# A change to a kernel

A Trainium2 kernel in raw Bass. Each change is traced through the code before it is run; then its result is given, and at the end why.

## The inputs

From the reference program:

~~~python
D_MODEL = 1024
BATCH = 1
SEQ = 1024
DEPTH = 2
ML_HEADS = 4
ML_DK = 64
ML_DV = 128
ML_CHUNK = 64
CONV_K = 4
GLA_HEADS = 4
GLA_DK = 64
GLA_DV = 128
GLA_CHUNK = 64
GLA_LOWRANK = 16
GLA_TAU = 16.0
ML_QK_W = ML_HEADS * ML_DK
ML_V_W = ML_HEADS * ML_DV
GLA_QK_W = GLA_HEADS * GLA_DK
GLA_V_W = GLA_HEADS * GLA_DV
AB_SPLITS = (2 * ML_QK_W, ML_V_W, ML_V_W, ML_HEADS, ML_HEADS, GLA_QK_W, GLA_QK_W, GLA_V_W, GLA_V_W, GLA_LOWRANK)
AB_IN = sum(AB_SPLITS)
AB_OUT = ML_V_W + GLA_V_W
SWA_Q_HEADS = 16
SWA_KV_HEADS = 2
SWA_HEAD_DIM = 64
SWA_GROUP = SWA_Q_HEADS // SWA_KV_HEADS
WINDOW = 128
ROT_DIM = SWA_HEAD_DIM // 4
ROPE_THETA = 500000.0
QKV_W = (SWA_Q_HEADS + 2 * SWA_KV_HEADS) * SWA_HEAD_DIM
N_GROUPS = 4
EXPERTS_PER_GROUP = 8
N_EXPERTS = N_GROUPS * EXPERTS_PER_GROUP
TOP_K = 2
D_FF_EXPERT = 512
MOE_BLOCK = 128
EPS = 1e-6
kernel_name = "hybrid_mlstm_gla_swa_hmoe"
F32 = jnp.float32
~~~

The reference program's inputs, by name, type and shape:

~~~text
x: float32 [1, 1024, 1024]
positions: int32 [1, 1024]
mix_norm: float32 [2, 1024]
ffn_norm: float32 [2, 1024]
final_norm: float32 [1024]
ab_w_in: float32 [1, 1024, 3096]
ab_conv_w: float32 [1, 4, 512]
ab_conv_b: float32 [1, 512]
ml_igate_b: float32 [1, 4]
ml_fgate_b: float32 [1, 4]
ml_head_norm: float32 [1, 512]
gla_w_lr_up: float32 [1, 16, 256]
gla_gate_b: float32 [1, 256]
gla_head_norm: float32 [1, 512]
ab_w_out: float32 [1, 1024, 1024]
swa_w_qkv: float32 [1, 1024, 1280]
swa_b_qkv: float32 [1, 1280]
swa_sinks: float32 [1, 16]
swa_w_o: float32 [1, 1024, 1024]
swa_b_o: float32 [1, 1024]
router_group_w: float32 [2, 1024, 4]
router_group_b: float32 [2, 4]
router_expert_w: float32 [2, 1024, 32]
router_expert_b: float32 [2, 32]
expert_w_gate: float32 [2, 32, 1024, 512]
expert_w_up: float32 [2, 32, 1024, 512]
expert_w_down: float32 [2, 32, 512, 1024]
~~~

## The kernel

This version passes the check below. Parts that the changes do not touch are left out, as marked.

~~~python
from contextlib import ExitStack
import concourse.bass as bass
from concourse import mybir
F32 = mybir.dt.float32
F32R = mybir.dt.float32r
I32 = mybir.dt.int32
U32 = mybir.dt.uint32
ALU = mybir.AluOpType
ACT = mybir.ActivationFunctionType
AX = mybir.AxisListType
ds = bass.ds
P = 128
BANK = 512
# ... lines 14 to 18 left out
GLA_CHUNK = 64
GLA_TAU = 16.0
Q_HEADS, KV_HEADS, HEAD_DIM, WINDOW = 16, 2, 64, 128
# ... lines 22 to 24 left out
N_EXPERTS = N_GROUPS * PER_GROUP
# ... lines 26 to 41 left out
    def sb(self, name, shape, dtype=F32):
        return self.ctx.enter_context(self.nc.sbuf_tensor(f"{self.prefix}_{name}", shape, dtype))
# ... lines 44 to 57 left out
class Routing:
    def __init__(self, mem):
        self.hot, self.top = mem.sb("hot", [P, 2, 2, N_EXPERTS]), mem.sb("top", [P, 8, 8])
# ... lines 61 to 73 stand in the diff
    groups = logits[:, t, 0:GROUP_COLS]
    v.max(R.group_top, groups)
    dve.drain()
    v.max_index(R.group_at, R.group_top, groups)
# ... lines 78 to 82 left out
def choose_last(v, dve, c, R, t):
# ... lines 84 to 87 left out
    v.tensor_tensor(R.hot[:, t % 2], bc(c["iota"][:, 0:N_EXPERTS], 1, 2), bc(R.chosen_at[:, 0:2], 2, N_EXPERTS), ALU.is_equal)
# ... lines 89 to 107 left out
def mark_hot(v, dve, c, R, t, marked):
    for k in range(2):
        v.tensor_scalar(R.slot_hot[:, k], c["iota"][:], R.slot[:, k:k + 1], None, ALU.is_equal)
    for k in range(2):
        last = v.scalar_tensor_tensor(R.block_hot[:, k], bc(c["iota"][:, 0:LEVELS], 2, N_EXPERTS), R.level[:, k:k + 1], bc(R.valued[:, k], 1, LEVELS), ALU.is_equal, ALU.mult)
# ... lines 113 to 122 left out
    return last
def take_entries(v, R, t, entered):
# ... lines 125 to 138 stand in the diff
    return mem.sb(f"{name}_hi", shape, F32R), mem.sb(f"{name}_lo", shape, F32R)
class FirstExpert:
    def __init__(self, mem, layer):
        self.hi_ready = mem.sem(f"first{layer}_hi_ready")
        self.gathered = [mem.sem(f"first{layer}_gathered{j}") for j in range(2)]
# ... lines 144 to 154 left out
def experts(nc, keeper, c, A, layer, R, logits, weight, w_rows, u_rows, y_rows, raw, raw_ready, over, after, ahead):
    E, UNITS, RAW, SPLIT = N_EXPERTS, 12, len(raw), 4
# ... lines 157 to 160 left out
    with ExitStack() as ctx:
        mem = Memory(nc, ctx, f"exp{layer}", keeper)
# ... lines 163 to 193 left out
        gathered, scattered = ahead.gathered, [mem.sem(f"scattered{j}") for j in range(2)]
        lo_ready = [mem.sem(f"lo_ready{s}") for s in range(SPLIT)]
        unit_done, x_turned_s, x_hi_s, x_cols_s, silu_done, hid_ready, hid_turned_s, hid_hi_s, hid_cols_s, y_copied, y_free = (
# ... lines 197 to 230 left out
        def gpsimd(pool):
            pool.sem_inc(y_free, 1)
            def scatter(e):
                pool.wait_ge(y_copied, e + 2)
                pool.indirect_dma_start(y_rows, bass.IndirectOffsetOnAxis(ap=rows_y[:, e:e + 1], axis=0), y[e % 2][:], None,
                                        bounds_check=2047, oob_is_err=False).then_inc(scattered[e % 2], 16)
            def make_hot(pool, j):
                for t in range(8):
                    nc.gpsimd.tensor_scalar(hots[j][:, t], c["iota"][:], tokens[:, j, t:t + 1], None, ALU.is_equal).then_inc(hot_made, 1)
            def finish(e):
                pool.wait_ge(scattered[e % 2], 16 * (e // 2) + 16 + 16 * kept * (e % 2))
# ... lines 242 to 280 left out
        def tensor(pe):
# ... lines 282 to 286 left out
                    last = nc.tensor.transpose(x_turned[:, k], x_rows[j][:, k * P:(k + 1) * P], c["ident"][:])
                last.then_inc(x_turned_s, 1)
            def multiply(unit, x_parts, k0, K, outs, first, last_unit):
# ... lines 290 to 293 left out
                for k in range(K):
                    for n, out in enumerate(outs):
                        cols = slice(n * BANK, (n + 1) * BANK)
# ... lines 297 to 317 left out
                    last = nc.tensor.transpose(hid_turned[:, k], hid[:, k * P:(k + 1) * P], c["ident"][:])
# ... lines 319 to 321 left out
                nc.tensor.transpose(x_turned[:, k % 4], c["ident"][:], c["ident"][:])
# ... lines 323 to 325 left out
                    last = nc.tensor.transpose(x_turned[:, k], x_rows[0][:, k * P:(k + 1) * P], c["ident"][:])
# ... lines 327 to 350 left out
                    nc.tensor.transpose(x_turned[:, k % 4], c["ident"][:], c["ident"][:])
# ... lines 352 to 421 left out
        def vector(dve):
# ... lines 423 to 484 left out
            dve.sem_inc(y_copied, 1)
            make_lo((0, 3))
            if not weighted:
                v.tensor_scalar(hot[:, 0], c["iota"][:], tokens[:, 0, 0:1], None, ALU.is_equal)
# ... lines 489 to 519 left out
        def until_last_rows(engine, halves=2):
            engine.wait_ge(last_made, halves)
        def multiply_last(t, outs, first, halves=(0, 1)):
            for out, half in zip(outs, halves):
                cols = row_halves[half]
# ... lines 525 to 527 left out
        def until_kept_rows(engine):
            engine.wait_ge(hot_made, 8 * kept)
            engine.wait_ge(kept_made, 2)
# ... lines 531 to 535 left out
        def until_rows_turned(engine):
            engine.wait_ge(x_turned_s, E)
        def until_rows_stored(engine):
            engine.wait_ge(scattered[0], 16 * ((E - kept + 1) // 2))
            engine.wait_ge(scattered[1], 16 * (E // 2) + (16 if weighted else 0))
        def until_all_stored(engine):
            engine.wait_ge(scattered[1], 16 * (E // 2) + 16)
        def until_last_unit(engine, u):
            engine.wait_ge(unit_done, done_count((last_pair, u)))
        def until_slot_read(engine, s):
            u = {0: 2, 1: 3, 2: 4, 3: 5, 4: 6, 5: 7}[s]
            engine.wait_ge(lo_ready[split_slot((0, u))], lo_count((last_pair, u)))
# ... lines 548 to 553 left out
def experts_over(nc, keeper, c, A, layer, R, u_rows, y_rows):
# ... lines 555 to 558 left out
    with ExitStack() as ctx:
        mem = Memory(nc, ctx, f"over{layer}", keeper)
# ... lines 561 to 564 left out
        mem.sb("pad", [P, 7 * BANK])
        gate, down = mem.sb("gate", [P, 8, BANK]), mem.sb("down", [P, 4, 1024])
# ... lines 567 to 575 stand in the diff
                    first()
                with engine.Fori(0, LEVELS - 1) as level:
                    with engine.If(count > level):
                        with engine.Fori(0, E) as e:
# ... lines 580 to 582 left out
                engine.wait_ge(s["ended"], 1)
        def sync(sp):
            def body(b, e):
                sp.wait_ge(s["y_made"], b + 1)
                for dst, src in ((gate, w_gate), (up, w_up), (down, w_down)):
                    sp.dma_start(dst[:], src[ds(e, 1)].rearrange("e p k n -> p (e k) n")).then_inc(s["weights"], 16)
            each_block(sp, body)
        def gpsimd(pool):
            def clear():
                nc.gpsimd.memset(x_rows[:], 0.0)
                pool.sem_inc(s["stored"], 1)
                pool.drain()
            def end():
                pool.sem_inc(s["ended"], 1)
            def body(b, e):
                nc.gpsimd.tensor_copy(idx_u[:], R.rows_u[:, ds(b + E, 1)])
                pool.drain()
                pool.indirect_dma_start(x_rows[:], None, u_rows, bass.IndirectOffsetOnAxis(ap=idx_u[:], axis=0),
                                        bounds_check=1023, oob_is_err=False).then_inc(s["gathered"], 16)
                pool.wait_ge(s["y_copied"], b + 1)
                nc.gpsimd.tensor_copy(idx_y[:], R.rows_y[:, ds(b + E, 1)])
                pool.drain()
                pool.indirect_dma_start(y_rows, bass.IndirectOffsetOnAxis(ap=idx_y[:], axis=0), y[:], None,
                                        bounds_check=2047, oob_is_err=False).then_inc(s["scattered"], 16)
                pool.wait_ge(s["scattered"], 16 * b + 16)
                pool.sem_inc(s["stored"], 1)
            each_block(pool, body, clear, end)
        def tensor(pe):
            pe.sem_inc(s["y_made"], 1)
            def body(b, e):
                pe.wait_ge(s["gathered"], 16 * b + 16)
                for k in range(8):
                    last = nc.tensor.transpose(x_turned[:, k], x_rows[:, k * P:(k + 1) * P], c["ident"][:])
                last.then_inc(s["x_turned_"], 1)
                pe.wait_ge(s["x_cols_"], b + 1)
                pe.wait_ge(s["weights"], 48 * b + 48)
# ... lines 619 to 621 left out
                last.then_inc(s["multiplied"], 1)
                pe.wait_ge(s["hid_"], b + 1)
                for k in range(4):
                    last = nc.tensor.transpose(hid_turned[:, k], hid[:, k * P:(k + 1) * P], c["ident"][:])
                last.then_inc(s["hid_turned_"], 1)
                pe.wait_ge(s["hid_cols_"], b + 1)
# ... lines 628 to 631 left out
                last.then_inc(s["y_made"], 1)
            each_block(pe, body)
        def scalar(act):
            def body(b, e):
                act.wait_ge(s["multiplied"], b + 1)
                nc.scalar.activation(silu[:], gate_out[:], ACT.Silu).then_inc(s["silued"], 1)
                act.wait_ge(s["y_made"], b + 2)
                act.wait_ge(s["stored"], b + 1)
# ... lines 640 to 645 stand in the diff
                    last = nc.vector.tensor_copy(x_cols[:, 4 * half:4 * half + 4], x_turned[:, 4 * half:4 * half + 4])
                last.then_inc(s["x_cols_"], 1)
                dve.wait_ge(s["silued"], b + 1)
                nc.vector.tensor_tensor(hid[:], silu[:], up_out[:], ALU.mult).then_inc(s["hid_"], 1)
                dve.wait_ge(s["hid_turned_"], b + 1)
                nc.vector.tensor_copy(hid_cols[:], hid_turned[:]).then_inc(s["hid_cols_"], 1)
# ... lines 652 to 655 left out
def load_first_units(sp, A, layer, raw, raw_ready, slots=range(6)):
    for m, (name, e) in enumerate((("expert_w_gate", 0), ("expert_w_up", 0), ("expert_w_gate", 1))):
        src = A[name][layer, e].rearrange("(p a k) n -> a p k n", p=P, a=2)
        for half in range(2):
            s = 2 * m + half
            if s not in slots:
# ... lines 662 to 690 left out
def make_constants(nc, mem, A):
    c = {}
    for name, shape, dt in (
# ... lines 694 to 700 stand in the diff
        ("lr_up", [LR_LOW + LOWRANK + 1, GLA_HEADS * DK], F32), ("router_b", [P, 2, ROUTED], F32),
    ):
# ... lines 703 to 708 left out
    for name, src, n in params:
        row_loads.append((slice(at, at + n), src.rearrange("(k p) -> k p", p=P)))
# ... lines 711 to 756 left out
def layer0(nc, c, A, h, row_loads, const_loads, logits, router, gate_rows, u_rows, R, raw_ring, ring_ready, ahead):
    T, SLOTS, RAW, UNITS = 8, 3, 3, 9
    with ExitStack() as ctx:
        ahead.place(nc, 0, None)
        mem = Memory(nc, ctx, "l0")
# ... lines 762 to 781 left out
        slots = mem.sb("slots", [P, SLOTS, 1024])
# ... lines 783 to 787 left out
        gain_row, r_cols = mem.sb("gain_row", [P, 1024]), mem.sb("r_cols", [P, 8, P])
# ... lines 789 to 794 left out
        rows, junk = [gqk[:, j] for j in range(2)], gqk[:, 2]
# ... lines 796 to 800 left out
        chunks = lambda x: x.rearrange("p (k n) -> p k n", n=P)
        heads = lambda x: x.rearrange("p (h t) -> p h t", h=4)
        small = lambda name, n=4: mem.sb(name, [P, T, n])
# ... lines 804 to 814 left out
        root, scale, square = mem.sb("root", [P, T]), mem.sb("scale", [P, T]), c["causal_add"]
# ... lines 816 to 827 left out
        counted = bank(1)[:, 0:N_EXPERTS]
# ... lines 829 to 846 left out
        x_ready, raw_ready, w_ready, gates_ready, x_back, stored, gates_kept = ([mem.sem(f"{n}{j}") for j in range(k)] for n, k in (
# ... lines 848 to 858 left out
        with nc.Block() as block:
            @block.sync
            def _(sp):
# ... lines 862 to 877 left out
                sp.wait_ge(s["filled"], 1)
# ... lines 879 to 892 left out
                def load_gates(t):
                    if t < SLOTS:
                        sp.wait_ge(s["unit_done"], 7 * (N // 8 - 1) + 2 * t + 2)
                    sp.dma_start(slots[:, t % SLOTS], gate_rows[t * P:(t + 1) * P, :]).then_inc(gates_ready[t % SLOTS], 16)
                def load_x_again(t):
                    sp.wait_ge(s["rows_gated"], t + 1)
                    sp.dma_start(slots[:, t % SLOTS], x_tiles[t]).then_inc(x_back[t % SLOTS], 16)
# ... lines 900 to 907 left out
                load_w(7)
                sp.dma_start(gain_row[:], broadcast_row(A["ffn_norm"][0], P)).then_inc(s["gain_ready"], 16)
# ... lines 910 to 917 stand in the diff
                        load_x_again(t + 2)
                    if t + SLOTS < T:
                        sp.wait_ge(stored[t % SLOTS], 16 * (t // SLOTS + 1))
                        load_gates(t + SLOTS)
# ... lines 922 to 925 left out
                for j, n in enumerate((3, 3, 2)):
                    sp.wait_ge(stored[j], 16 * n)
                sp.wait_ge(s["consts_ready"], 16 * len(const_loads))
            @block.gpsimd
            def _(pool):
# ... lines 931 to 936 left out
                pool.sem_inc(s["filled"], 1)
# ... lines 938 to 957 left out
                def end_keys(t):
                    by_chunk = lambda x: x.rearrange("p a (c t) -> p a c t", t=GLA_CHUNK)
# ... lines 960 to 967 left out
                    for a in range(2):
                        last = g.tensor_tensor(by_chunk(k_end[t % 2][:])[:, a], by_chunk(gqk[:, 2:4, span(t)])[:, a], bc(g_exp[:, a, 2 * t:2 * t + 2], 2, GLA_CHUNK), ALU.mult)
# ... lines 970 to 973 left out
                pool.wait_ge(s["router_ready"], 32)
# ... lines 975 to 980 stand in the diff
                g.memset(ahead.x_rows[1][:], 0.0)
                pool.drain()
            @block.tensor
            def _(pe):
                mm = nc.tensor.matmul
                pe.wait_ge(s["filled"], 1)
                def early_turns(n):
                    for k in range(n):
                        nc.tensor.transpose(bank(3)[:, (k % 4) * P:(k % 4 + 1) * P], c["ident"][:], c["ident"][:])
# ... lines 990 to 995 left out
                        last = nc.tensor.transpose(x_turned[t % 2][:, k], rows[t % 2][:, k * P:(k + 1) * P], c["ident"][:])
# ... lines 997 to 1042 left out
                        last = nc.tensor.transpose(if_turned[:, t], small_cols[rows_, span(t)], c["ident"][rows_, rows_])
# ... lines 1044 to 1060 left out
                        last = nc.tensor.transpose(bank(6 + t % 2)[:, span(head)], bc(r[:, t, head], 1, P), c["ident"][:])
# ... lines 1062 to 1101 left out
                        nc.tensor.transpose(C_[:, a * P:(a + 1) * P], qk[:, 2 + a, span(t)], c["ident"][:])
                    for a in range(2):
                        last = nc.tensor.transpose(C_[:, 256 + a * P:256 + (a + 1) * P], k_end[t % 2][:, a], c["ident"][:])
# ... lines 1105 to 1109 left out
                        last = nc.tensor.transpose(C_[:, j * P:(j + 1) * P], prob[:, j * P:(j + 1) * P], c["ident"][:])
# ... lines 1111 to 1183 left out
                        last = nc.tensor.transpose(out_bank(u, half)[:, (k % 4) * P:(k % 4 + 1) * P], h[:, u, k * P:(k + 1) * P], c["ident"][:])
# ... lines 1185 to 1217 left out
                        last = nc.tensor.transpose(row_bank(u, half)[:, (k % 4) * P:(k % 4 + 1) * P], h[:, u, k * P:(k + 1) * P], c["ident"][:])
# ... lines 1219 to 1293 left out
                def idle_turns(n):
                    for k in range(n):
                        nc.tensor.transpose(ODD[:, (k % 4) * P:(k % 4 + 1) * P], c["ident"][:], c["ident"][:])
# ... lines 1297 to 1335 left out
                nc.tensor.transpose(bank(0)[:, 0:60], channel_rows, c["ident"][0:60, 0:60]).then_inc(s["by_channel_turned"], 1)
# ... lines 1337 to 1376 left out
            def _(act):
# ... lines 1378 to 1457 left out
                a.activation(lexp[:], lexp[:], ACT.Ln, bias=1.0).then_inc(s["gates_log"], 1)
                a.activation(z_log, z_log, ACT.Ln, bias=1.0).then_inc(s["z_logged"], 1)
# ... lines 1460 to 1518 left out
                def squares(t):
# ... lines 1520 to 1523 left out
                    for head in range(4):
                        a.activation(square[:], value(t, 0, head * DV, (head + 1) * DV), ACT.Square, bias=shift[:, t, head:head + 1],
                                     accum_out=spread[:, t, head:head + 1])
                        act.drain()
                    a.activation(rstd[:, t], spread[:, t], ACT.Sqrt, bias=c["eps"][:], scale=1.0 / DV).then_inc(s["spread_done"], 1)
# ... lines 1529 to 1538 left out
                def out_high(u, half):
# ... lines 1540 to 1542 left out
                    a.activation(o_hi[:, 4 * half:4 * half + 4], chunks(out_bank(u, half)), ACT.Copy).then_inc(s["o_hi_made"], 1)
                def h_root(u):
                    act.wait_ge(s["h_made"], 2 * u + 2)
                    a.activation(slots[:, u % SLOTS], h[:, u], ACT.Square, accum_out=c["sums"][:, u:u + 1])
                    act.drain()
                    a.activation(root[:, u:u + 1], c["sums"][:, u:u + 1], ACT.Sqrt, bias=c["eps"][:], scale=1.0 / 1024).then_inc(s["h_rooted"], 1)
                def router_cols(u, half):
                    act.wait_ge(s["r_turned"], 2 * u + half + 1)
# ... lines 1551 to 1559 stand in the diff
                for t in range(T):
                    u, w = t - 2, t - 3
# ... lines 1562 to 1565 left out
                    if w >= 0:
                        h_root(w)
                        router_cols(w, 1)
# ... lines 1569 to 1587 left out
                    if u >= 0:
                        router_cols(u, 0)
# ... lines 1590 to 1592 left out
                h_root(T - 3)
                router_cols(T - 3, 1)
                router_cols(T - 2, 0)
                out_high(T - 1, 0)
                out_high(T - 1, 1)
# ... lines 1598 to 1605 stand in the diff
                    act.wait_ge(ring_ready[u], 16)
                    a.activation(ahead.w_hi[u][:], raw_ring[u][:], ACT.Copy).then_inc(ahead.hi_ready, 1)
            @block.vector
            def _(dve):
                v = nc.vector
                flat = lambda x: x[:].rearrange("p t h -> p (t h)")
                def rows_of(t):
                    dve.wait_ge(s["rooted"], t + 1)
                    v.reciprocal(scale[:, t:t + 1], root[:, t:t + 1])
# ... lines 1615 to 1841 left out
                def out_low(u, half):
                    part = slice(4 * half, 4 * half + 4)
                    dve.wait_ge(s["o_hi_made"], 2 * u + half + 1)
                    v.tensor_tensor(o_lo[:, part], chunks(out_bank(u, half)), o_hi[:, part].bitcast(F32), ALU.subtract).then_inc(s["o_lo_made"], 1)
                def residual(u, b):
                    dve.wait_ge(s["o_made"], 2 * u + b + 1)
                    dve.wait_ge(x_back[u % SLOTS], 16 * (u // SLOTS + 1))
                    part = slice(b * BANK, (b + 1) * BANK)
                    v.tensor_tensor(h[:, u, part], sum_bank(u, b), slots[:, u % SLOTS, part], ALU.add).then_inc(s["h_made"], 1)
                def gate_rows_of(t):
                    dve.wait_ge(s["rows_scaled"], t + 1)
                    dve.wait_ge(gates_ready[t % SLOTS], 16 * (t // SLOTS + 1))
                    v.tensor_tensor(h[:, t], h[:, t], slots[:, t % SLOTS], ALU.mult).then_inc(s["rows_gated"], 1)
                def scale_of(u):
                    dve.wait_ge(s["h_rooted"], u + 1)
                    last = v.reciprocal(scale[:, u:u + 1], root[:, u:u + 1])
# ... lines 1858 to 1860 left out
                def normed_rows(u):
                    if u == 0:
                        dve.wait_ge(s["gain_ready"], 16)
                    by_chunk = lambda x: x.rearrange("p (q k) -> p k q", k=8)
                    v.scalar_tensor_tensor(chunks(slots[:, u % SLOTS]), by_chunk(h[:, u]), scale[:, u:u + 1], by_chunk(gain_row[:]), ALU.mult, ALU.mult)\
                        .then_inc(s["r_rows_made"], 1)
                by_chunk = lambda x: x.rearrange("p (q k) -> p k q", k=8)
                last_rows = chunks(slots[:, T % SLOTS])
                def gain_last_rows():
# ... lines 1870 to 1878 stand in the diff
                        dve.wait_ge(s["ranked"], t_ranked + 1)
                    if t_entered >= 0:
# ... lines 1881 to 1970 left out
                entries_of(a - 1)
                ranks_of(a)
# ... lines 1973 to 1984 stand in the diff
def layer1(nc, keeper, before, c, A, h, weight, y_rows, logits, router, u_rows, R, raw_ring, ring_ready, S, ahead):
    n_q, n_kv, half = Q_HEADS * HEAD_DIM, KV_HEADS * HEAD_DIM, ROT // 2
    n_qk, n_heads = n_q + n_kv, Q_HEADS + KV_HEADS
    GROUPS, PER, T = 4, 4, 8
# ... lines 1989 to 1992 left out
    with ExitStack() as ctx:
# ... lines 1994 to 1996 left out
            first.sb("before", [P, 5 * 2048])
# ... lines 1998 to 2000 left out
            first.sb("before", [P, 4 * 2048])
            kv_first = first.sb("kv_first", [P, 1024], F32R)
            first.sb("bias", [P, 1024])
            kv_low = first.sb("kv_low", [P, 8, 256], F32R)
        mem = Memory(nc, ctx, "l1", keeper)
# ... lines 2006 to 2020 left out
        row_a = mem.sb("row_a", [P, n_qk + n_kv])
# ... lines 2022 to 2025 left out
        work = [mem.sb(f"work{j}", [P, 1024]) for j in range(7)]
        work, split_work = [[x[n] for n in (3, 4, 0, 5, 6, 1, 2)] for x in (work, split_work)]
# ... lines 2028 to 2032 left out
        root, scale, neg_sinks = mem.sb("root", [P, T]), mem.sb("scale", [P, T]), mem.sb("neg_sinks", [P, Q_HEADS])
# ... lines 2034 to 2037 left out
        chunks = lambda x: x.rearrange("p (k n) -> p k n", k=8)
# ... lines 2039 to 2046 left out
        r_rows = [q[:, t + 2, 0:1024] for t in range(5)] + [raw_ring[4][:, 0:1024], late[:, 1], late[:, 2]]
        r_cols = chunks(bias_o)
        turned = mem.ps("turned", [P, 8, P])
        wide = [mem.ps(f"wide{j}", [P, 3 * BANK]) for j in range(2)]
# ... lines 2051 to 2058 left out
        counted = product[:, 0:N_EXPERTS]
# ... lines 2060 to 2066 left out
        w_ready, y_ready, stored = ([mem.sem(f"{n}{j}") for j in range(k)] for n, k in (("w_ready", 4), ("y_ready", 4), ("stored", 3)))
# ... lines 2068 to 2124 left out
        def sync(sp):
# ... lines 2126 to 2147 left out
            sp.dma_start(row_a[:], broadcast_row(A["swa_b_qkv"][0], P)).then_inc(s["bias_ready"], 16)
# ... lines 2149 to 2156 left out
                sp.wait_ge(s["w_used"], 2 * u + 2)
                sp.dma_start(w_raw[:, 2 * u:2 * u + 2], w_o[:, 2 * u:2 * u + 2]).then_inc(w_ready[u], 16)
# ... lines 2159 to 2166 stand in the diff
                    for j, n in enumerate((2, 1, 1)):
                        sp.wait_ge(stored[j], 16 * n)
                    load_first_units(sp, A, 1, raw_ring, ring_ready, (1, 2))
                if t == 5:
                    sp.wait_ge(stored[1], 32)
# ... lines 2172 to 2176 left out
            sp.wait_ge(stored[2], 32)
            load_first_units(sp, A, 1, raw_ring, ring_ready, (4,))
            for j, n in enumerate((3, 3, 2)):
                sp.wait_ge(stored[j], 16 * n)
        def gpsimd(pool):
# ... lines 2182 to 2228 left out
            def inverse_root(u):
                x, y, near = root[:, u:u + 1], scale[:, u:u + 1], newton[:, 0:1]
                pool.wait_ge(s["h_squared"], u + 1)
                g.tensor_scalar(x, c["sums"][:, u:u + 1], 1.0 / 1024, EPS, ALU.mult, ALU.add)
# ... lines 2233 to 2241 left out
                    pool.drain()
                    last = g.tensor_tensor(y, y, near, ALU.mult)
# ... lines 2244 to 2249 stand in the diff
            g.memset(ahead.x_rows[1][:], 0.0)
            pool.drain()
        def tensor(pe):
            def turn_first():
                for half, done, signal in ((0, "half_in", "half_turned"), (1, "combined", "u_turned")):
                    pe.wait_ge(s[done], 1)
                    for k in range(4 * half, 4 * half + 4):
                        last = nc.tensor.transpose(turned[:, k], h[:, 0, k * P:(k + 1) * P], c["ident"][:])
                    last.then_inc(s[signal], 1)
            def turn_u(t):
                pe.wait_ge(s["combined"], t + 1)
                pe.wait_ge(s["lo_made"], t)
                for k in range(8):
                    last = nc.tensor.transpose(turned[:, k], h[:, t, k * P:(k + 1) * P], c["ident"][:])
                last.then_inc(s["u_turned"], 1)
            def split_product(out_cols, hi, lo, w_done, part=range(8)):
                for k in part:
                    if w_done is not None:
                        pe.wait_ge(s["w_split"], w_done + k // 2)
                    for b in range(2):
                        cols = slice(b * BANK, (b + 1) * BANK)
# ... lines 2271 to 2273 left out
            def last_rows(t):
# ... lines 2275 to 2311 left out
                    last = nc.tensor.transpose(turned[:, k], q[:, 0, k * P:(k + 1) * P], c["ident"][:])
                last.then_inc(s["q_turned"], 1)
            def turn_k(t, dst):
# ... lines 2315 to 2317 left out
                nc.tensor.transpose(dst, q[:, t, n_q:n_qk], c["ident"][:]).then_inc(s["k_turned"], 1)
# ... lines 2319 to 2346 left out
                    last = nc.tensor.transpose(turned_at(G)[:, i], by_head(masked[G % 3])[:, i], c["ident"][:])
# ... lines 2348 to 2374 left out
            def project_out(u, b, first, end):
                hi, lo = o_halves[u % 2]
                cols = slice(b * BANK, (b + 1) * BANK)
                for k in range(first, end):
                    if k % 2 == 0 and b == 0:
                        pe.wait_ge(s["o_lo_made"], GROUPS * u + k // 2 + 1)
                    if k == 0 and u >= 1:
                        pe.wait_ge(s["h_made"], 2 * u - 1 + b)
# ... lines 2383 to 2392 left out
            def turn_rows(u, half):
                pe.wait_ge(s["h_made"], 2 * u + half + 1)
# ... lines 2395 to 2407 left out
                    last = nc.tensor.transpose(dst[:, (k % 4) * P:(k % 4 + 1) * P], h[:, u, k * P:(k + 1) * P], c["ident"][:])
# ... lines 2409 to 2429 left out
            def count():
                nc.tensor.matmul(counted, c["ones_exact"][:], R.both[:, (T - 1) % 4], start=True, stop=False)
                nc.tensor.matmul(counted, c["ones_exact"][:], R.before[:, (T - 1) % 4], start=False, stop=True).then_inc(s["counted"], 1)
            def idle_turns(n):
                for k in range(n):
                    nc.tensor.transpose(product[:, BANK + (k % 4) * P:BANK + (k % 4 + 1) * P], c["ident"][:], c["ident"][:])
            units = {(0, 0): (0, 1), (0, 1): (1, 4), (1, 0): (4, 5), (1, 1): (5, 8), (2, 0): (8, 9), (2, 1): (9, 12), (3, 0): (12, 13), (3, 1): (13, 16)}
            first_units = {(0, 0): (0, 1), (0, 1): (1, 2), (1, 0): (2, 4), (1, 1): (4, 5), (2, 0): (5, 8), (2, 1): (8, 10), (3, 0): (10, 13), (3, 1): (13, 16)}
            def between(n, g, late):
# ... lines 2439 to 2447 left out
                if u >= 0:
                    first, end = (units if u else first_units)[g, late]
# ... lines 2450 to 2455 stand in the diff
                project_out(b, 0, 0, 6)
                turn_rows(a, 1)
# ... lines 2458 to 2461 left out
                project_out(b, 1, 0, 4)
                turn_rows(b, 0)
# ... lines 2464 to 2475 stand in the diff
                enter(b)
                idle_turns(18)
            spare = wide[1][:, 2 * BANK:]
            def early_turns(n):
                for k in range(n):
                    nc.tensor.transpose(spare[:, (k % 4) * P:(k % 4 + 1) * P], c["ident"][:], c["ident"][:])
            early_turns(10)
            last_rows(0)
# ... lines 2484 to 2512 left out
        def scalar(act):
            a = nc.scalar
            def root_of(t):
# ... lines 2516 to 2520 left out
                a.activation(root[:, t:t + 1], c["sums"][:, t:t + 1], ACT.Sqrt, bias=c["eps"][:], scale=1.0 / 1024).then_inc(s["rooted"], 1)
# ... lines 2522 to 2559 left out
            def h_squares(u):
                act.wait_ge(s["h_made"], 2 * u + 2)
                a.activation(r_rows[u] if u + 1 < T else work[0][:], h[:, u], ACT.Square, accum_out=c["sums"][:, u:u + 1]).then_inc(s["h_squared"], 1)
            def router_cols(u, half):
                act.wait_ge(s["r_turned"], 2 * u + half + 1)
                if u == 0 and half == 0:
                    act.wait_ge(s["h_biased"], T)
# ... lines 2567 to 2575 stand in the diff
            for half, done, signal in ((0, "half_turned", "half_hi"), (1, "u_turned", "hi_made")):
                part = slice(4 * half, 4 * half + 4)
# ... lines 2578 to 2593 left out
            for G in range(LAST):
# ... lines 2595 to 2597 left out
                if w >= 0 and g < 2:
                    router_cols(w, g)
# ... lines 2600 to 2608 left out
                if w >= 0 and g == 0:
                    h_squares(w)
                if G in W_O_HIGH_AT:
# ... lines 2612 to 2621 stand in the diff
                act.wait_ge(ring_ready[u], 16)
                a.activation(ahead.w_hi[u][:], raw_ring[u][:], ACT.Copy).then_inc(ahead.hi_ready, 1)
        def vector(dve):
# ... lines 2625 to 2638 left out
            def last_in():
                dve.drain()
                for half, signal in enumerate(("half_in", "combined")):
                    cols = slice(half * BANK, (half + 1) * BANK)
                    dve.wait_ge(s["last_in"], half + 1)
                    v.scalar_tensor_tensor(h[:, 0, cols], proj[0][:, cols], before.w_last[:, 0:1], h[:, 0, cols], ALU.mult, ALU.add).then_inc(s[signal], 1)
# ... lines 2645 to 2660 left out
            def take_qkv(t):
# ... lines 2662 to 2668 left out
                v.scalar_tensor_tensor(q[:, t], wide[t % 2][:, 0:n_qk], scale[:, t:t + 1], row_a[:, 0:n_qk], ALU.mult, ALU.add).then_inc(s["taken"], 1)
# ... lines 2670 to 2713 left out
            def residual(u, b):
# ... lines 2715 to 2717 left out
                v.tensor_tensor(h[:, u, part], h[:, u, part], product[:, part], ALU.add).then_inc(s["h_made"], 1)
            def late_scale(u):
                dve.wait_ge(s["h_rooted"], u - T + 3)
                v.reciprocal(scale[:, u:u + 1], root[:, u:u + 1]).then_inc(s["h_scaled"], 1)
                dve.drain()
            by_chunk = lambda x: x.rearrange("p (q k) -> p k q", k=8)
            def normed_rows(u):
                if u == 0:
                    dve.wait_ge(s["gain_ready"], 16)
                in_rows = lambda x: x.rearrange("p (q k) -> p q k", k=8)
                dve.wait_ge(s["h_scaled"], u + 1)
                v.scalar_tensor_tensor(r_rows[u].rearrange("p (k q) -> p q k", k=8), in_rows(h[:, u]), scale[:, u:u + 1], in_rows(row_a[:, 0:1024]), ALU.mult, ALU.mult)\
                    .then_inc(s["r_rows_made"], 1)
# ... lines 2731 to 2739 stand in the diff
                if t_ranked >= 0:
                    dve.wait_ge(s["ranked"], t_ranked + 1)
# ... lines 2742 to 2845 left out
            mark(a)
            late_scale(b)
# ... lines 2848 to 2859 stand in the diff
    S.sync, S.gpsimd, S.tensor, S.scalar, S.vector, S.sync_early, S.scalar_early, S.vector_early = sync, gpsimd, tensor, scalar, vector, sync_early, scalar_early, vector_early
    S.until_first_tile = until_first_tile
def finish(nc, keeper, before, c, A, h, weight, y_rows, out, S):
    T, ACC = 8, 4
# ... lines 2864 to 2866 left out
    with ExitStack() as ctx:
        mem = Memory(nc, ctx, "finish", keeper)
        y = [None] + [mem.sb(f"y{t}", [P, 2, 1024]) for t in range(1, T)]
        gain, junk = mem.sb("gain", [P, 1024]), mem.sb("junk", [P, 1024])
# ... lines 2871 to 2874 left out
        scale, root = mem.sb("scale", [P, T]), mem.sb("root", [P, T])
# ... lines 2876 to 2879 left out
        diag_made, row_scaled, row_added, rows_in, summed, combined, rooted, inverted, half_normed, gain_ready, made, pool_made, stored = (
            mem.sem(x) for x in ("diag_made", "row_scaled", "row_added", "rows_in", "summed", "combined", "rooted", "inverted",
                                 "half_normed", "gain_ready", "made", "pool_made", "stored"))
        until_made = lambda engine, t: engine.wait_ge(*(
# ... lines 2884 to 2886 left out
        def sync(sp):
            before.until_rows_stored(sp)
            before.until_rows_turned(sp)
            for t in range(T):
                if 1 <= t < 7:
                    before.until_slot_read(sp, t - 1)
                if t == 7:
                    before.until_last_unit(sp, 4)
                    sp.dma_start(gain[:], broadcast_row(A["final_norm"], P)).then_inc(gain_ready, 16)
                sp.dma_start(y[t][:], y_rows[256 * t:256 * t + 256, :].rearrange("(p k) d -> p k d", k=2)).then_inc(y_ready[t], 16)
            for t in order:
                until_made(sp, t)
                sp.dma_start(out[0, t * P:(t + 1) * P, :], h[:, t]).then_inc(stored, 16)
            sp.wait_ge(stored, 16 * T)
        def gpsimd(pool):
# ... lines 2902 to 2906 left out
            pool.wait_ge(gain_ready, 16)
# ... lines 2908 to 2931 left out
        def scalar_first(act):
            before.until_last_unit(act, 3)
            for n, t in enumerate(by_tensor):
                nc.scalar.activation(diag[:, n], c["ident"][:], ACT.Copy, scale=weight[:, 1, t:t + 1]).then_inc(diag_made, 1)
# ... lines 2936 to 2944 left out
        def scalar(act):
            def square(t):
# ... lines 2947 to 2949 left out
                nc.scalar.activation(root[:, t:t + 1], c["sums"][:, t:t + 1], ACT.Sqrt, bias=c["eps"][:], scale=1.0 / 1024).then_inc(rooted, 1)
# ... lines 2951 to 2996 left out
    S.sync, S.gpsimd, S.tensor, S.scalar, S.vector, S.sync_early, S.scalar_early, S.vector_early = sync, gpsimd, tensor, scalar, vector, sync_early, scalar_early, vector_early
    S.scalar_first, S.vector_first, S.tensor_early = scalar_first, vector_first, tensor_early
# ... lines 2999 to 3004 left out
        mem = Memory(nc, ctx, "base")
        h = mem.sb("h", [P, 8, 1024])
        logits, router, weight = mem.sb("logits", [P, 8, ROUTED]), mem.sb("router", [P, 8, ROUTED]), mem.sb("weight", [P, 2, 8])
        R = Routing(mem)
# ... lines 3009 to 3043 left out
~~~

## The check

Each version is built for the chip and then run in the instruction-level simulator with its race detector on. The run must end, and the outputs must be finite and agree with the reference within bounds. A version can fail by a data race, a semaphore race, a deadlock, NaN or inf, wrong values, a read of memory that it has not written, or a refusal by the build. The simulator fills memory that was never written with NaN and refuses most reads of bytes that still belong to an earlier tile.

## Change 1, to the kernel above

~~~diff
--- before.py
+++ after.py
@@ -61,13 +61,13 @@
         self.rows_u, self.rows_y = mem.sb("rows_u", [P, TABLE], I32), mem.sb("rows_y", [P, TABLE], I32)
         self.late, self.levels = mem.sb("late", [P, 2]), mem.sb("levels", [1, 1], I32)
         small = mem.sb("choice", [P, 8])
-        self.most, self.filled = small[:, 0:1], small[:, 1:2]
+        self.most, self.filled, self.full = small[:, 0:1], small[:, 1:2], mem.sb("full", [P, 8])[:]
     def scratch(self, x, exact, y):
         self.slot_hot, self.valued = exact[:, 0:256].rearrange("p (k n) -> p k n", k=2), y[:, 318:382].rearrange("p (k n) -> p k n", k=2)
         self.block_hot, self.work = exact[:, 256:768].rearrange("p (k l n) -> p k l n", k=2, l=LEVELS), x[:, 256:320].rearrange("p (k n) -> p k n", k=2)
         self.both, self.before = (exact[:, at:at + 128].rearrange("p (t e) -> p t e", t=4) for at in (768, 896))
         self.made, self.masked = y[:, 0:256], y[:, 256:288]
-        self.group_top, self.full = y[:, 288:296], y[:, 318:326]
+        self.group_top = y[:, 288:296]
         self.group_at, self.chosen_at = y[:, 296:304].bitcast(U32), y[:, 304:312].bitcast(U32)
         self.place, self.slot, self.level = (y[:, at:at + 2].bitcast(I32) for at in (312, 314, 316))
 def choose_first(v, dve, c, R, logits, t):
@@ -125,14 +125,14 @@
     if t == 0:
         return v.tensor_scalar(R.made, entered, float(UNUSED), None, ALU.add)
     return v.tensor_tensor(R.rows_y[:] if t + 1 == LEVELS else R.made, R.made, entered, ALU.add)
-def take_levels(v, dve, c, R, counted):
+def take_most(v, R, counted):
     v.tensor_reduce(R.most, counted, AX.X, ALU.max)
-    dve.drain()
+def take_levels(v, dve, c, R):
     v.tensor_scalar(R.full, c["limits"][:, 1:], R.most, None, ALU.is_lt)
     dve.drain()
     v.tensor_reduce(R.filled, R.full, AX.X, ALU.add)
     dve.drain()
-    v.tensor_copy(R.levels[:], R.filled[0:1, :])
+    return v.tensor_copy(R.levels[:], R.filled[0:1, :])
 def make_tables(v, R):
     return v.tensor_scalar(R.rows_u[:], R.rows_y[:], 1, None, ALU.logical_shift_right)
 def split_tensor(mem, name, shape):
@@ -567,9 +567,10 @@
         idx_u, idx_y = mem.sb("idx_u", [P, 1], I32), mem.sb("idx_y", [P, 1], I32)
         x_turned, gate_out, up_out = mem.ps("x_turned", [P, 8, P]), mem.ps("gate_out", [P, BANK]), mem.ps("up_out", [P, BANK])
         hid_turned, y_out = mem.ps("hid_turned", [P, 4, P]), mem.ps("y_out", [P, 1024])
-        names = ("weights", "gathered", "x_turned_", "x_cols_", "multiplied", "silued", "hid_", "hid_turned_", "hid_cols_", "y_made", "y_copied", "scattered", "stored", "ended")
+        names = ("weights", "gathered", "x_turned_", "x_cols_", "multiplied", "silued", "hid_", "hid_turned_", "hid_cols_", "y_made", "y_copied", "scattered", "stored", "ended", "leveled")
         s = {n: mem.sem(n) for n in names}
         def each_block(engine, body, first=None, last=None):
+            engine.wait_ge(s["leveled"], 1)
             count = engine.value_load(R.levels[0:1, 0:1], min_val=0, max_val=LEVELS - 1)
             with engine.If(count > 0):
                 if first is not None:
@@ -640,6 +641,7 @@
                 nc.scalar.activation(y[:], y_out[:], ACT.Copy).then_inc(s["y_copied"], 1)
             each_block(act, body)
         def vector(dve):
+            take_levels(nc.vector, dve, c, R).then_inc(s["leveled"], 1)
             def body(b, e):
                 dve.wait_ge(s["x_turned_"], b + 1)
                 for half in range(2):
@@ -694,7 +696,7 @@
         ("ident", [P, P], F32), ("tri", [P, P], F32), ("tri_strict", [P, P], F32R), ("ones_exact", [P, P], F32R),
         ("tri_gla", [P, P], F32), ("causal_add", [P, P], F32), ("last_row", [P, P], F32),
         ("band", [P, 2, P], F32),
-        ("iota", [P, P], F32), ("token2", [P, 8], F32), ("eps", [P, 1], F32), ("sums", [P, 8], F32),
+        ("iota", [P, P], F32), ("token2", [P, 8], F32), ("eps", [P, 1], F32), ("sums", [P, 8], F32), ("half_sum", [P, 2], F32),
         ("group", [P, N_EXPERTS], F32), ("value", [P, 2, 8], F32), ("limits", [P, LEVELS + 1], F32),
         ("by_channel", [P, 60], F32),
         ("gate_bias", [P, 8], F32), ("sinks", [P, Q_HEADS], F32),
@@ -910,8 +912,9 @@
                 load_x_again(0)
                 load_x_again(1)
                 for t in range(T):
-                    sp.wait_ge(s["r_rows_made"], t + 1)
-                    if t + 1 == T:
+                    if t + 1 < T:
+                        sp.wait_ge(s["r_rows_made"], t + 1)
+                    else:
                         sp.wait_ge(s["last_rows_scaled"], 1)
                     sp.dma_start(u_rows[t * P:(t + 1) * P, :], slots[:, (t if t + 1 < T else T) % SLOTS]).then_inc(stored[t % SLOTS], 16)
                     if t + 2 < T:
@@ -975,6 +978,12 @@
                 g.tensor_tensor(router[:], router[:], bc(c["ffn_gain0"], 2, ROUTED), ALU.mult).then_inc(s["router_scaled"], 1)
                 for t in range(3, T):
                     end_keys(t)
+                by_chunk = lambda x: x.rearrange("p (q k) -> p k q", k=8)
+                pool.wait_ge(s["gain_ready"], 16)
+                pool.wait_ge(stored[T % SLOTS], 32)
+                pool.wait_ge(s["h_made"], 2 * T)
+                g.tensor_tensor(chunks(slots[:, T % SLOTS])[:, :, 64:P], by_chunk(h[:, T - 1])[:, :, 64:P], by_chunk(gain_row[:])[:, :, 64:P], ALU.mult)\
+                    .then_inc(s["last_gained"], 1)
                 pool.wait_ge(s["o_made"], 2 * T)
                 g.memset(ahead.x_rows[0][:], 0.0)
                 pool.wait_ge(stored[0], 48)
@@ -1551,9 +1560,20 @@
                     if half == 0 and u >= 1:
                         act.wait_ge(s["r_done"], u)
                     a.activation(r_cols[:, 4 * half:4 * half + 4], chunks(row_bank(u, half)), ACT.Copy).then_inc(s["r_cols_made"], 1)
+                def h_root_last():
+                    u, junk = T - 1, slots[:, (T - 1) % SLOTS]
+                    for half in range(2):
+                        cols = slice(half * BANK, (half + 1) * BANK)
+                        act.wait_ge(s["h_made"], 2 * u + half + 1)
+                        a.activation(junk[:, cols], h[:, u, cols], ACT.Square, accum_out=c["half_sum"][:, 0:1] if half == 0 else c["sums"][:, u:u + 1])
+                        act.drain()
+                        if half == 0:
+                            a.activation(c["half_sum"][:, 1:2], c["half_sum"][:, 0:1], ACT.Identity, bias=c["eps"][:], scale=1.0 / 1024)
+                    router_cols(u, 1)
+                    a.activation(root[:, u:u + 1], c["sums"][:, u:u + 1], ACT.Sqrt, bias=c["half_sum"][:, 1:2], scale=1.0 / 1024).then_inc(s["h_rooted"], 1)
                 def scale_last_rows():
-                    rows_b = chunks(slots[:, T % SLOTS])[:, :, 0:64]
-                    act.wait_ge(s["last_gained"], 1)
+                    rows_b = slots[:, T % SLOTS]
+                    act.wait_ge(s["last_gained"], 2)
                     act.wait_ge(s["last_scaled"], 1)
                     a.activation(rows_b, rows_b, ACT.Copy, scale=scale[:, T - 1:T]).then_inc(s["last_rows_scaled"], 1)
                 copy_k_end(0)
@@ -1598,8 +1618,7 @@
                 h_root(T - 2)
                 router_cols(T - 2, 1)
                 router_cols(T - 1, 0)
-                h_root(T - 1)
-                router_cols(T - 1, 1)
+                h_root_last()
                 scale_last_rows()
                 act.wait_ge(s["o_made"], 2 * T)
                 for u in range(2):
@@ -1870,9 +1889,6 @@
                     dve.wait_ge(stored[T % SLOTS], 32)
                     v.tensor_tensor(last_rows[:, :, 0:64], by_chunk(h[:, T - 1])[:, :, 0:64], by_chunk(gain_row[:])[:, :, 0:64], ALU.mult)\
                         .then_inc(s["last_gained"], 1)
-                def norm_last_rows():
-                    v.scalar_tensor_tensor(last_rows[:, :, 64:P], by_chunk(h[:, T - 1])[:, :, 64:P], scale[:, T - 1:T], by_chunk(gain_row[:])[:, :, 64:P],
-                                           ALU.mult, ALU.mult).then_inc(s["r_rows_made"], 1)
                 def take_logits(u, t_ranked, t_entered, summed=None):
                     dve.wait_ge(s["r_done"], u + 1)
                     if t_ranked >= 0:
@@ -1973,12 +1989,11 @@
                 mark(a)
                 scale_of(b)
                 take_logits(b, -1, -1)
-                norm_last_rows()
                 ranks_of(b)
                 mark(b)
                 entries_of(a)
                 dve.wait_ge(s["counted"], 1)
-                take_levels(v, dve, c, R, counted)
+                take_most(v, R, counted)
                 entries_of(b)
                 dve.drain()
                 make_tables(v, R)
@@ -2159,8 +2174,9 @@
             sp.wait_ge(s["taken"], 2 * T)
             sp.dma_start(row_a[:, 0:1024], broadcast_row(A["ffn_norm"][1], P)).then_inc(s["gain_ready"], 16)
             for t in range(T):
-                sp.wait_ge(s["r_rows_made"], t + 1)
-                if t + 1 == T:
+                if t + 1 < T:
+                    sp.wait_ge(s["r_rows_made"], t + 1)
+                else:
                     sp.wait_ge(s["last_rows_scaled"], 1)
                 sp.dma_start(u_rows[t * P:(t + 1) * P, :], r_rows[t]).then_inc(stored[t % 3], 16)
                 if t == 3:
@@ -2244,6 +2260,11 @@
                 last.then_inc(s["h_scaled"], 1)
             for u in range(T - 2):
                 inverse_root(u)
+            by_chunk = lambda x: x.rearrange("p (q k) -> p k q", k=8)
+            pool.wait_ge(s["gain_ready"], 16)
+            pool.wait_ge(s["h_made"], 2 * T)
+            g.tensor_tensor(chunks(r_rows[T - 1])[:, :, 64:P], by_chunk(h[:, T - 1])[:, :, 64:P], by_chunk(row_a[:, 0:1024])[:, :, 64:P], ALU.mult)\
+                .then_inc(s["last_gained"], 1)
             pool.wait_ge(s["o_made"], 2 * T)
             g.memset(ahead.x_rows[0][:], 0.0)
             pool.wait_ge(stored[0], 48)
@@ -2450,6 +2471,9 @@
                     project_out(u, first // 8, first % 8, (end - 1) % 8 + 1)
                 if w >= 0 and (g, late) == (1, 0):
                     turn_rows(w, 1)
+            def spare_turns(n):
+                for k in range(n):
+                    nc.tensor.transpose(wide[1][:, 2 * BANK + (k % 4) * P:2 * BANK + (k % 4 + 1) * P], c["ident"][:], c["ident"][:])
             def after_attention():
                 a, b = T - 2, T - 1
                 turn_rows(a, 0)
@@ -2464,12 +2488,14 @@
                 project_out(b, 1, 4, 6)
                 enter(a - 1)
                 project_out(b, 1, 6, 8)
+                spare_turns(6)
                 turn_rows(b, 1)
                 rank(a)
                 route_product(b, range(4))
+                spare_turns(4)
                 route_product(b, range(4, 8))
                 enter(a)
-                idle_turns(24)
+                idle_turns(20)
                 rank(b)
                 count()
                 idle_turns(14)
@@ -2567,9 +2593,14 @@
                 elif half == 0:
                     act.wait_ge(s["r_made"], u)
                 a.activation(r_cols[:, 4 * half:4 * half + 4], four(row_bank(u, half)), ACT.Copy).then_inc(s["r_cols_made"], 1)
+            def last_square(half):
+                u, cols = T - 1, slice(half * BANK, (half + 1) * BANK)
+                act.wait_ge(s["h_made"], 2 * u + half + 1)
+                a.activation(work[0][:, cols], h[:, u, cols], ACT.Square, accum_out=c["half_sum"][:, 0:1] if half == 0 else c["sums"][:, u:u + 1])
+                act.drain()
             def scale_last_rows():
-                rows_b = chunks(r_rows[T - 1])[:, :, 0:64]
-                act.wait_ge(s["last_gained"], 1)
+                rows_b = r_rows[T - 1]
+                act.wait_ge(s["last_gained"], 2)
                 act.wait_ge(s["h_scaled"], T)
                 a.activation(rows_b, rows_b, ACT.Copy, scale=scale[:, T - 1:T]).then_inc(s["last_rows_scaled"], 1)
             w_high(act, 2)
@@ -2612,10 +2643,17 @@
                     w_o_high(W_O_HIGH_AT[G][1])
             for u in (T - 2, T - 1):
                 router_cols(u, 0)
-                h_squares(u)
-                act.drain()
-                a.activation(root[:, u:u + 1], c["sums"][:, u:u + 1], ACT.Sqrt, bias=c["eps"][:], scale=1.0 / 1024).then_inc(s["h_rooted"], 1)
-                router_cols(u, 1)
+                if u + 1 < T:
+                    h_squares(u)
+                    act.drain()
+                    a.activation(root[:, u:u + 1], c["sums"][:, u:u + 1], ACT.Sqrt, bias=c["eps"][:], scale=1.0 / 1024).then_inc(s["h_rooted"], 1)
+                    router_cols(u, 1)
+                else:
+                    last_square(0)
+                    a.activation(c["half_sum"][:, 1:2], c["half_sum"][:, 0:1], ACT.Identity, bias=c["eps"][:], scale=1.0 / 1024)
+                    last_square(1)
+                    router_cols(u, 1)
+                    a.activation(root[:, u:u + 1], c["sums"][:, u:u + 1], ACT.Sqrt, bias=c["half_sum"][:, 1:2], scale=1.0 / 1024).then_inc(s["h_rooted"], 1)
             scale_last_rows()
             act.wait_ge(s["o_made"], 2 * T)
             for u in range(2):
@@ -2731,9 +2769,6 @@
             def gain_last_rows():
                 v.tensor_tensor(chunks(r_rows[T - 1])[:, :, 0:64], by_chunk(h[:, T - 1])[:, :, 0:64], by_chunk(row_a[:, 0:1024])[:, :, 0:64], ALU.mult)\
                     .then_inc(s["last_gained"], 1)
-            def norm_last_rows():
-                v.scalar_tensor_tensor(chunks(r_rows[T - 1])[:, :, 64:P], by_chunk(h[:, T - 1])[:, :, 64:P], scale[:, T - 1:T], by_chunk(row_a[:, 0:1024])[:, :, 64:P],
-                                       ALU.mult, ALU.mult).then_inc(s["r_rows_made"], 1)
             def take_logits(u, t_ranked, t_entered):
                 dve.wait_ge(s["r_made"], u + 1)
                 dve.wait_ge(s["h_scaled"], u + 1)
@@ -2848,12 +2883,11 @@
             take_logits(b, -1, -1)
             choose_one(b)
             choose_two(b)
-            norm_last_rows()
             ranks_of(b)
             mark(b)
             entries_of(a)
             dve.wait_ge(s["counted"], 1)
-            take_levels(v, dve, c, R, counted)
+            take_most(v, R, counted)
             entries_of(b)
             dve.drain()
             make_tables(v, R)
~~~

### Trace

1. The diff in order.
   - `Routing`: `full` leaves the scratch `y[:, 318:326]` and becomes its own [P, 8] tile.
   - `take_levels` is split. `take_most` stays in the layers, and the rest returns its last copy.
   - `experts_over`: new semaphore `leveled`. VectorE runs `take_levels` there, and each engine waits before `value_load`.
   - `make_constants`: new `half_sum` [P, 2].
   - Layer 0: sync's wait for the last tile changes. GpSimd writes columns 64:P of `slots[:, 2]`. ScalarE uses `h_root_last` and scales the whole row. VectorE loses `norm_last_rows`.
   - Layer 1: the same changes on `r_rows[7]`, plus `last_square` into `work[0]`, `spare_turns` on `wide[1]`, and `idle_turns(20)` in place of 24.

2. Levels: who writes `R.most` before `take_levels` reads it? `take_most` reduces `counted` into `choice[:, 0:1]`, then come `entries_of(b)` and `dve.drain()`, all on VectorE. The later `tensor_scalar` in the over phase is behind that drain. `R.full` is written before `tensor_reduce` reads it, with a drain between, and `R.filled` likewise. Shape: `exact[:, 256:768]` is 2·LEVELS·32 = 512 columns, so LEVELS is 8. `limits[:, 1:]` has 8 columns, as does `full`. The own tile also frees `full` from scratch that the expert phase could have reused.

3. Is `R.levels` read early? `take_levels(...).then_inc(s["leveled"], 1)` attaches to the final copy. Each engine calling `each_block` waits `leveled >= 1` before `value_load`, VectorE included. The increment stands outside the `If`, so it fires at count 0 too. It has one producer, one increment and no cycle.

4. Layer 0, last row slot. T % SLOTS = 8 % 3 = 2. Does GpSimd overwrite data that the row DMA still reads? Slot 2 carried tiles 2 and 5, and `stored[2]` is incremented at t = 2 and t = 5, so `pool.wait_ge(stored[T % SLOTS], 32)` covers both. `load_x_again(t + 2)` and `load_gates(t + SLOTS)` stop at tile 7, so nothing reloads slot 2 afterwards. `h_made >= 16` covers both halves of h[:, 7], and `gain_ready` covers `gain_row`.

5. Shapes: `chunks(...)` gives [P, 8, 128] and `by_chunk(...)` gives [P, 8, 128]. The slices 64:P are [P, 8, 64] on all three operands. They lie in SBUF, which GpSimd can reach. VectorE writes 0:64 and GpSimd writes 64:128, so the bytes are disjoint. Each adds 1 to `last_gained`; 2 is the total, so `wait_ge(..., 2)` can be met only by both. The ScalarE copy then multiplies all 1024 columns by `scale`, after `last_scaled`.

6. Does the missing increment of `r_rows_made` hang sync? Tiles 0 to 6 give 7 increments, and sync waits for 1 to 7. At t = 7 it waits only for `last_rows_scaled`, which implies that both halves and the scaling are done. The printed lines show no other waiter for 8.

7. `h_root_last`, layer 0: junk is `slots[:, 1]`. With `h_made >= 15`, `residual(7, 0)` has finished with columns 0:512 of that slot. The second half waits for 16, so the halves follow the residual reads. Row 4's DMA from slot 1 was complete before x for tile 7 was loaded there. Numerically, `half_sum[:, 1]` is s0/1024 + eps, and the root is sqrt(s1/1024 + that). A drain follows the first square before Identity, and another follows the second square before Sqrt. The Identity result is therefore also behind a drain. The constants `half_sum` and `sums` are each written before they are read.

8. Could moving Sqrt behind `router_cols(7, 1)` close a cycle? That copy waits for `r_turned` 16, which needs h[:, 7], already made. VectorE's `scale_of(b)` waits for `h_rooted`, and only then come `take_logits(b)` and `ranks_of(b)`. In layer 1, TensorE issues `turn_rows(b, 1)` before `rank(a)`, `route_product(b, ...)` and `rank(b)`, so the turn does not sit behind anything needing the last scale. The inner waits of `turn_rows` are partly left out. No cycle shows.

9. Does GpSimd's new wait starve someone? In layer 0 it follows the last `end_keys`, and the next line already waited for `o_made` 16. `h_made` comes one VectorE step later. In layer 1 it follows the six `inverse_root` calls, so no scale needed earlier is held back. `last_gained` reaches 2 without depending on ScalarE's scaling.

10. Layer 1, `r_rows[7]` = `late[:, 2]`: GpSimd now writes the upper half after `gain_ready` and `h_made >= 16`. `row_a` is reloaded only after `taken` 16, and GpSimd waits for that load. The lines defining `late` are left out. VectorE's retained half writes the same row at about the same stage without naming further waits, and `h_made` 16 places all of TensorE's attention and output work before the write.

11. Layer 1, `last_square(0)` writes `work[0][:, 0:512]` at `h_made` 15 rather than 16. Can TensorE still read `work[0]`? `project_out(b, 1, ...)` is then in flight and reads `o_halves[1]`. The printed lines do not place `o_halves` among the work tiles. Masked probabilities, if held there, have been turned before `project_out(b, 0)` ends, because the skill's TensorE page has matmuls completing in program order. This stays open, with no printed overlap.

12. `spare_turns` writes the third bank of `wide[1]`. `turned` holds 2 banks and the two `wide` tensors 3 each, so all 8 are owned and `product` must alias some. The existing `idle_turns` uses product's second bank, which `residual(b, 1)` reads at the first new place, so without a wait another bank is required there. Would the spare bank hold a live sum or a tile that ScalarE or VectorE reads? The skill's PSUM page makes access by two engines to the same bank and quadrant at the same time an error. The lines naming `row_bank`, the route sum and the rank outputs are left out, so no collision is shown. `early_turns` uses that same bank as spare at the start, which proves nothing about this later stage.

13. Space: `full` adds 32 bytes per partition and `half_sum` 8. The growth is small.

14. Weighing: the printed counts, drains and slot waits all close. The riskiest new access among them is GpSimd's write into slot 2, closed by `stored[2] >= 32` and `last_gained >= 2`. What stays possible is a race through unseen aliases, at `wide[1]`'s third bank or `work[0]`'s first half. The forecast is a pass, with a data race as the main alternative.

Verdict before the run: it passes the check (chance of passing: 69 in 100).

### Result

The version failed with a data race.

~~~text
RaceCondition: Single-core race (core 0)
READ(l0_prep) without proper synchronization with prior op WRITE(l0_prep) which is DVE instruction #582, but this READ is only synchronized with DVE instructions through #581.
Prior Instruction I-5115 : DVE TensorTensor wait:S[l0_entered]>=7 out=[dt.float32@l0_prep_set:[[384, 128], [1, 256]]] in=[dt.float32@l0_prep_set:[[384, 128], [1, 256]], dt.float32@l0_pair1_set+640:[[1024, 128], [1, 256]]] op=AluOpType.add 
[cut]
~~~

## Trying a fix

The message's `wait:S[l0_entered]>=7` and #582 belong to the prior write. It adds 256 columns of `l0_prep` to 256 others and writes them back, as the `R.made` branch of `take_entries` does: tile 6, `entries_of(a)`. The reader's instruction is cut, and what it has synchronized ends at #581. Likely it is tile 7's `take_entries` in `entries_of(b)`, which reads `R.made` and writes `R.rows_y`. The old `take_levels` stood between them and drained twice. The split put `take_most` there, one reduction without a drain; the wait for `counted` does not order that write either. A repair must finish tile 6's addition before tile 7's reads it. A drain after `take_most` does so, leaving the level work moved. Layer 1 has the same sequence, so it gets one too.

~~~diff
--- before.py
+++ after.py
@@ -1995,4 +1995,5 @@
                 dve.wait_ge(s["counted"], 1)
                 take_most(v, R, counted)
+                dve.drain()
                 entries_of(b)
                 dve.drain()
@@ -2889,4 +2890,5 @@
             dve.wait_ge(s["counted"], 1)
             take_most(v, R, counted)
+            dve.drain()
             entries_of(b)
             dve.drain()
~~~

In both layers the drain stands after tile 6's write of `R.made` and before tile 7's read, restoring the order that `take_levels` used to give. It adds no semaphore count, no bytes and no wait on another engine, so a new deadlock is unlikely. The run stopped in layer 0, so layer 1's `spare_turns` on `wide[1]` and `last_square` in `work[0]` may still hide a race through left-out aliases. A pass is likelier than that. Chance of passing: 77 in 100.

The patched version passed the check.

The pass bears out the reader that the try called likely: with the order before tile 7's add restored, no race remains. The patch cures the fault and keeps the change. The body of `entries_of` is left out; that it runs `take_entries` rests on its name and on the operands in the message. The old `take_levels` did not drain "twice": it held three `dve.drain()` lines. Layer 1's drain was not tested alone, and the patched version was not run on a chip.

## Why change 1 failed

By the checker's rule, a VectorE read of what an earlier VectorE instruction wrote needs a drain between, or a wait for a semaphore count that shows that write complete; queue order is not enough, and neither is a wait for other work, such as `counted`. Before the change the first `dve.drain()` of `take_levels` already gave it.

For the chip, the Trainium skill's Vector engine page reports that one intervening DVE op removed the measured stale reads. `take_most` is such an op, so a chip may not show this fault.

The trace in hindsight. Step 2 stopped short, though what it says of its own values holds. It followed `R.most` through "`entries_of(b)` and `dve.drain()`", and `R.full` and `R.filled` through the drains of `take_levels`, and asked only who wrote the moved values. No step asked what else the removed drains protected at the old place.

The printed lines show it. `take_entries` chains on `R.made` (`R.made, R.made, entered, ALU.add`), and the diff marks `-    dve.drain()` directly after the reduction, with the next `dve.drain()` only after `entries_of(b)`.

Step 14's "the printed counts, drains and slot waits all close" was therefore false. It also named GpSimd's write into slot 2 as the riskiest access, which was not the fault.

Steps 11 and 12 left possible races at `work[0]` and `wide[1]`. The patched version differs from the failing one only by the two drains, so it keeps those lines, and the simulator found no race there.

To carry over. When a helper holding drains is moved out from between two same-engine steps, list every write before it that a step after it reads, including chained accumulations such as `R.made`, besides the helper's own operands.
